# Earlier prefetch of the first sample-attention key pages: key slot placement over the weight ring, and the waits on the sync and gpsimd queues

A Trainium2 kernel in raw Bass, reviewed for correctness before it was run.

## The reference

~~~python
import jax, jax.numpy as jnp
from jax import lax
import numpy as np
D_MODEL = 2048
BATCH = 1
SEQ = 512
DEPTH = 1
DEC_BATCH = 8
DEC_SEQ = 4
PAST_LEN = 2048
PAGE_SIZE = 128
EPS = 1e-6
D_RNN = D_MODEL // 2
LRU_BLOCKS = 16
LRU_BLOCK_W = D_RNN // LRU_BLOCKS
CONV_W = 4
LRU_C = 8.0
MLA_HEADS = 16
Q_LORA = D_MODEL // 4
KV_LORA = D_MODEL // 8
NOPE_DIM = 128
ROPE_DIM = 64
V_DIM = 128
ROPE_THETA = 10000.0
Q_BLOCK = 128
MEM_TOKENS = 256
MEM_HEADS = 4
MEM_HEAD_DIM = D_MODEL // 8
N_BRANCH = 3
PEER_HEADS = 8
PEER_KEYS = 128
PEER_EXPERTS = PEER_KEYS * PEER_KEYS
PEER_KEY_DIM = 128
PEER_TOPK = 16
PEER_BLOCK = 128
kernel_name = "hybrid_rglru_mla_mem_peer_step"
def rmsnorm(x, g):
    xf = x.astype(jnp.float32)
    y = xf * lax.rsqrt(jnp.mean(xf * xf, axis=-1, keepdims=True) + EPS)
    return (y * g.astype(jnp.float32)).astype(x.dtype)
def rope(x, pos):
    half = ROPE_DIM // 2
    inv = ROPE_THETA ** (-jnp.arange(half, dtype=jnp.float32) / half)
    ang = pos.astype(jnp.float32)[:, None] * inv[None, :]
    ang = ang.reshape((ang.shape[0],) + (1,) * (x.ndim - 3) + (half,))
    cos, sin = jnp.cos(ang).astype(x.dtype), jnp.sin(ang).astype(x.dtype)
    x1, x2 = x[..., :half], x[..., half:]
    return jnp.concatenate([x1 * cos - x2 * sin, x1 * sin + x2 * cos], axis=-1)
def causal_conv(xr, conv0, conv_w, conv_b):
    s = xr.shape[1]
    xcat = jnp.concatenate([conv0.astype(xr.dtype), xr], axis=1)
    out = conv_b + sum(xcat[:, k:k + s] * conv_w[k] for k in range(CONV_W))
    return out, xcat[:, s:]
def rglru(xc, h0, w_rec_a, b_rec_a, w_rec_x, b_rec_x, lru_lambda):
    b, s, _ = xc.shape
    xf = xc.astype(jnp.float32)
    xb = xf.reshape(b, s, LRU_BLOCKS, LRU_BLOCK_W)
    r = jax.nn.sigmoid(jnp.einsum('bsni,nij->bsnj', xb, w_rec_a.astype(jnp.float32)).reshape(b, s, D_RNN) + b_rec_a.astype(jnp.float32))
    i = jax.nn.sigmoid(jnp.einsum('bsni,nij->bsnj', xb, w_rec_x.astype(jnp.float32)).reshape(b, s, D_RNN) + b_rec_x.astype(jnp.float32))
    log_a = -LRU_C * r * jax.nn.softplus(-lru_lambda.astype(jnp.float32))
    a = jnp.exp(log_a)
    u = jnp.sqrt(-jnp.expm1(2.0 * log_a)) * (i * xf)
    def step(h, au):
        a_t, u_t = au
        h = a_t * h + u_t
        return h, h
    h_last, hs = lax.scan(step, h0.astype(jnp.float32), (jnp.swapaxes(a, 0, 1), jnp.swapaxes(u, 0, 1)))
    return jnp.swapaxes(hs, 0, 1).astype(xc.dtype), h_last.astype(xc.dtype)
def mla_attend(q_abs, q_pe, ckv, kpe, q_pos, k_pos):
    scale = (NOPE_DIM + ROPE_DIM) ** -0.5
    def one_block(blk):
        qa, qp, pos = blk
        s = (jnp.einsum('bqhc,bkc->bhqk', qa, ckv).astype(jnp.float32)
             + jnp.einsum('bqhr,bkr->bhqk', qp, kpe).astype(jnp.float32)) * scale
        s = jnp.where(k_pos[None, :] <= pos[:, None], s, -jnp.inf)
        p = jax.nn.softmax(s, axis=-1).astype(ckv.dtype)
        return jnp.einsum('bhqk,bkc->bqhc', p, ckv)
    b, sq = q_abs.shape[:2]
    if sq > Q_BLOCK and sq % Q_BLOCK == 0:
        nb = sq // Q_BLOCK
        def split(t):
            return jnp.moveaxis(t.reshape((b, nb, Q_BLOCK) + t.shape[2:]), 1, 0)
        o = lax.map(one_block, (split(q_abs), split(q_pe), q_pos.reshape(nb, Q_BLOCK)))
        return jnp.moveaxis(o, 0, 1).reshape(q_abs.shape)
    return one_block((q_abs, q_pe, q_pos))
def mem_attend(q, k, v):
    s = jnp.einsum('bshd,bmhd->bhsm', q, k).astype(jnp.float32) * (MEM_HEAD_DIM ** -0.5)
    p = jax.nn.softmax(s, axis=-1).astype(v.dtype)
    return jnp.einsum('bhsm,bmhd->bshd', p, v)
def peer(h, w_peer_query, peer_sub_keys, peer_u, peer_v):
    shp = h.shape
    h2 = h.reshape(-1, D_MODEL)
    t = h2.shape[0]
    nb = -(-t // PEER_BLOCK)
    hp = jnp.pad(h2, ((0, nb * PEER_BLOCK - t), (0, 0))).reshape(nb, PEER_BLOCK, D_MODEL)
    def one_block(hb):
        tb = hb.shape[0]
        q = jnp.einsum('td,dhpk->thpk', hb, w_peer_query)
        s = jnp.einsum('thpk,hpnk->thpn', q, peer_sub_keys).astype(jnp.float32)
        s1, i1 = lax.top_k(s[:, :, 0], PEER_TOPK)
        s2, i2 = lax.top_k(s[:, :, 1], PEER_TOPK)
        cand = (s1[..., :, None] + s2[..., None, :]).reshape(tb, PEER_HEADS, PEER_TOPK * PEER_TOPK)
        cidx = (i1[..., :, None] * PEER_KEYS + i2[..., None, :]).reshape(tb, PEER_HEADS, PEER_TOPK * PEER_TOPK)
        top, sel = lax.top_k(cand, PEER_TOPK)
        idx = jnp.take_along_axis(cidx, sel, axis=-1)
        w = jax.nn.softmax(top, axis=-1)
        act = jax.nn.gelu(jnp.einsum('thkd,td->thk', peer_u[idx], hb).astype(jnp.float32))
        return jnp.einsum('thk,thkd->td', (w * act).astype(hb.dtype), peer_v[idx])
    out = lax.map(one_block, hp)
    return out.reshape(-1, D_MODEL)[:t].reshape(shp)
def hybrid_layer(x, mem_k, mem_v, h0, conv0, ckv_past, krope_past,
                 g_mix, w_in, conv_w, conv_b, w_rec_a, b_rec_a, w_rec_x, b_rec_x, lru_lambda, w_o_lru,
                 g_q_a, w_q_b, g_kv_a, w_kv_b, w_o_mla, w_o_mem, w_out,
                 g_ffn, w_peer_query, peer_sub_keys, peer_u, peer_v, g_final):
    b, s, _ = x.shape
    p_len = ckv_past.shape[1]
    h = rmsnorm(x, g_mix)
    proj = h @ w_in
    offsets = np.cumsum([D_RNN, D_RNN, Q_LORA, KV_LORA + ROPE_DIM, MEM_HEADS * MEM_HEAD_DIM]).tolist()
    xr, gr, qa, kva, qm, gates = jnp.split(proj, offsets, axis=-1)
    xc, conv_last = causal_conv(xr, conv0, conv_w, conv_b)
    y_lru, h_last = rglru(xc, h0, w_rec_a, b_rec_a, w_rec_x, b_rec_x, lru_lambda)
    y_lru = y_lru * jax.nn.gelu(gr)
    q_pos = p_len + jnp.arange(s)
    q = jnp.einsum('bsc,chd->bshd', rmsnorm(qa, g_q_a), w_q_b)
    q_nope, q_pe = q[..., :NOPE_DIM], rope(q[..., NOPE_DIM:], q_pos)
    ckv_new = rmsnorm(kva[..., :KV_LORA], g_kv_a)
    krope_new = rope(kva[..., KV_LORA:], q_pos)
    ckv_all = jnp.concatenate([ckv_past.astype(x.dtype), ckv_new], axis=1)
    krope_all = jnp.concatenate([krope_past.astype(x.dtype), krope_new], axis=1)
    k_pos = jnp.arange(p_len + s)
    q_abs = jnp.einsum('bshn,chn->bshc', q_nope, w_kv_b[..., :NOPE_DIM])
    o_lat = mla_attend(q_abs, q_pe, ckv_all, krope_all, q_pos, k_pos)
    o_mla = jnp.einsum('bshc,chv->bshv', o_lat, w_kv_b[..., NOPE_DIM:]).reshape(b, s, MLA_HEADS * V_DIM)
    o_mem = mem_attend(qm.reshape(b, s, MEM_HEADS, MEM_HEAD_DIM), mem_k, mem_v).reshape(b, s, MEM_HEADS * MEM_HEAD_DIM)
    g_l, g_a, g_m = jnp.split(jax.nn.sigmoid(gates), N_BRANCH, axis=-1)
    merged = g_l * (y_lru @ w_o_lru) + g_a * (o_mla @ w_o_mla) + g_m * (o_mem @ w_o_mem)
    x = x + merged @ w_out
    x = x + peer(rmsnorm(x, g_ffn), w_peer_query, peer_sub_keys, peer_u, peer_v)
    return rmsnorm(x, g_final), ckv_new, krope_new, h_last, conv_last
def setup_inputs(seed: int = 0) -> dict:
    key = jax.random.key(seed)
    ks = jax.random.split(key, 40)
    f32 = jnp.float32
    def nrm(k, shape, scale):
        return jax.random.normal(k, shape, f32) * scale
    def gain(k, d):
        return 1.0 + 0.01 * jax.random.normal(k, (d,), f32)
    n_pages = PAST_LEN // PAGE_SIZE
    n_used = DEC_BATCH * n_pages
    n_pool = n_used + (n_used + 3) // 4
    page_table = jax.random.permutation(ks[0], n_pool)[:n_used].reshape(DEC_BATCH, n_pages).astype(jnp.int32)
    in_width = 2 * D_RNN + Q_LORA + KV_LORA + ROPE_DIM + MEM_HEADS * MEM_HEAD_DIM + N_BRANCH * D_MODEL
    a_c = jax.random.uniform(ks[1], (D_RNN,), f32, minval=0.9, maxval=0.999)
    p_a = a_c ** (1.0 / LRU_C)
    lru_lambda = jnp.log(p_a) - jnp.log1p(-p_a)
    return {
        'x_prompt': nrm(ks[2], (BATCH, SEQ, D_MODEL), 1.0),
        'x_sample': nrm(ks[3], (DEC_BATCH, DEC_SEQ, D_MODEL), 1.0),
        'cache_mla_ckv': nrm(ks[4], (n_pool, PAGE_SIZE, KV_LORA), 1.0),
        'cache_mla_krope': nrm(ks[5], (n_pool, PAGE_SIZE, ROPE_DIM), 1.0),
        'cache_mem_k': nrm(ks[6], (DEC_BATCH, MEM_TOKENS, MEM_HEADS, MEM_HEAD_DIM), 1.0),
        'cache_mem_v': nrm(ks[7], (DEC_BATCH, MEM_TOKENS, MEM_HEADS, MEM_HEAD_DIM), 1.0),
        'state_lru_h': nrm(ks[8], (DEC_BATCH, D_RNN), 0.5),
        'state_lru_conv': nrm(ks[9], (DEC_BATCH, CONV_W - 1, D_RNN), 1.0),
        'page_table': page_table,
        'mem_prompt': nrm(ks[10], (BATCH, MEM_TOKENS, D_MODEL), 1.0),
        'g_mix': gain(ks[11], D_MODEL),
        'w_in': nrm(ks[12], (D_MODEL, in_width), D_MODEL ** -0.5),
        'conv_w': nrm(ks[13], (CONV_W, D_RNN), CONV_W ** -0.5),
        'conv_b': nrm(ks[14], (D_RNN,), 0.01),
        'w_rec_a': nrm(ks[15], (LRU_BLOCKS, LRU_BLOCK_W, LRU_BLOCK_W), LRU_BLOCK_W ** -0.5),
        'b_rec_a': nrm(ks[16], (D_RNN,), 0.01),
        'w_rec_x': nrm(ks[17], (LRU_BLOCKS, LRU_BLOCK_W, LRU_BLOCK_W), LRU_BLOCK_W ** -0.5),
        'b_rec_x': nrm(ks[18], (D_RNN,), 0.01),
        'lru_lambda': lru_lambda,
        'w_o_lru': nrm(ks[19], (D_RNN, D_MODEL), D_RNN ** -0.5),
        'g_q_a': gain(ks[20], Q_LORA),
        'w_q_b': nrm(ks[21], (Q_LORA, MLA_HEADS, NOPE_DIM + ROPE_DIM), Q_LORA ** -0.5),
        'g_kv_a': gain(ks[22], KV_LORA),
        'w_kv_b': nrm(ks[23], (KV_LORA, MLA_HEADS, NOPE_DIM + V_DIM), KV_LORA ** -0.5),
        'w_o_mla': nrm(ks[24], (MLA_HEADS * V_DIM, D_MODEL), (MLA_HEADS * V_DIM) ** -0.5),
        'g_mem': gain(ks[25], D_MODEL),
        'w_mem_k': nrm(ks[26], (D_MODEL, MEM_HEADS, MEM_HEAD_DIM), D_MODEL ** -0.5),
        'w_mem_v': nrm(ks[27], (D_MODEL, MEM_HEADS, MEM_HEAD_DIM), D_MODEL ** -0.5),
        'w_o_mem': nrm(ks[28], (MEM_HEADS * MEM_HEAD_DIM, D_MODEL), (MEM_HEADS * MEM_HEAD_DIM) ** -0.5),
        'w_out': nrm(ks[29], (D_MODEL, D_MODEL), D_MODEL ** -0.5),
        'g_ffn': gain(ks[30], D_MODEL),
        'w_peer_query': nrm(ks[31], (D_MODEL, PEER_HEADS, 2, PEER_KEY_DIM), D_MODEL ** -0.5),
        'peer_sub_keys': nrm(ks[32], (PEER_HEADS, 2, PEER_KEYS, PEER_KEY_DIM), PEER_KEY_DIM ** -0.5),
        'peer_u': nrm(ks[33], (PEER_EXPERTS, D_MODEL), D_MODEL ** -0.5),
        'peer_v': nrm(ks[34], (PEER_EXPERTS, D_MODEL), PEER_HEADS ** -0.5),
        'g_final': gain(ks[35], D_MODEL),
    }
def reference(x_prompt, x_sample, cache_mla_ckv, cache_mla_krope, cache_mem_k, cache_mem_v,
              state_lru_h, state_lru_conv, page_table, mem_prompt,
              g_mix, w_in, conv_w, conv_b, w_rec_a, b_rec_a, w_rec_x, b_rec_x, lru_lambda, w_o_lru,
              g_q_a, w_q_b, g_kv_a, w_kv_b, w_o_mla, g_mem, w_mem_k, w_mem_v, w_o_mem, w_out,
              g_ffn, w_peer_query, peer_sub_keys, peer_u, peer_v, g_final):
    weights = (g_mix, w_in, conv_w, conv_b, w_rec_a, b_rec_a, w_rec_x, b_rec_x, lru_lambda, w_o_lru,
               g_q_a, w_q_b, g_kv_a, w_kv_b, w_o_mla, w_o_mem, w_out,
               g_ffn, w_peer_query, peer_sub_keys, peer_u, peer_v, g_final)
    dt = x_prompt.dtype
    b = x_prompt.shape[0]
    mn = rmsnorm(mem_prompt, g_mem)
    mem_k_prompt = jnp.einsum('bmd,dhk->bmhk', mn, w_mem_k)
    mem_v_prompt = jnp.einsum('bmd,dhk->bmhk', mn, w_mem_v)
    y_prompt, ckv_prompt, krope_prompt, lru_h_prompt, lru_conv_prompt = hybrid_layer(
        x_prompt, mem_k_prompt, mem_v_prompt,
        jnp.zeros((b, D_RNN), dt), jnp.zeros((b, CONV_W - 1, D_RNN), dt),
        jnp.zeros((b, 0, KV_LORA), dt), jnp.zeros((b, 0, ROPE_DIM), dt), *weights)
    db = x_sample.shape[0]
    ckv_past = cache_mla_ckv[page_table].reshape(db, -1, KV_LORA)
    krope_past = cache_mla_krope[page_table].reshape(db, -1, ROPE_DIM)
    y_sample, ckv_sample, krope_sample, lru_h_sample, lru_conv_sample = hybrid_layer(
        x_sample, cache_mem_k, cache_mem_v, state_lru_h, state_lru_conv, ckv_past, krope_past, *weights)
    return (y_prompt, y_sample, ckv_prompt, krope_prompt, mem_k_prompt, mem_v_prompt,
            lru_h_prompt, lru_conv_prompt, ckv_sample, krope_sample, lru_h_sample, lru_conv_sample)
_drawn_inputs = setup_inputs
def setup_inputs(seed=0):
    import zlib
    import numpy as np
    out = dict(_drawn_inputs(seed))
    spreads = {}
    factors = {'g_mix': 4.391,
     'b_rec_a': 41.909,
     'b_rec_x': 30.55,
     'g_q_a': 8.0,
     'g_kv_a': 6.3,
     'g_mem': 15.282,
     'g_ffn': 12.156,
     'g_final': 33.813,
     'conv_b': 4.848}
    for name, (base, spread) in spreads.items():
        noise = np.random.default_rng([zlib.crc32(name.encode()), seed]).standard_normal(out[name].shape)
        drawn = base * np.exp(spread * noise) if base else spread * noise
        out[name] = __import__('jax').numpy.asarray(drawn.astype(out[name].dtype))
    for name, factor in factors.items():
        out[name] = (out[name] * factor).astype(out[name].dtype)
    return out
~~~

## The kernel before

This version passed the check below.

Parts that the change does not touch are left out, as marked.

~~~python
from contextlib import ExitStack
import numpy as np
import concourse.bass as bass
from concourse import mybir
F32 = mybir.dt.float32
U32 = mybir.dt.uint32
I32 = mybir.dt.int32
ALU = mybir.AluOpType
ACT = mybir.ActivationFunctionType
AX = mybir.AxisListType
ds = bass.ds
P = 128
D = 2048
SETUP = 16 * 12
KD = D // P
SEQ = 512
NB = 8
NS = 4
SAMP = NB * NS
T = SEQ + SAMP
HALF = T // 2
NRNN = 8
MLA_H = 16
ROPE = 64
PAGES = 16
PAST = PAGES * P
PAIRED = NB // 2
KSLOTS, VSLOTS = 5, 8
MEM = 256
MEM_H = 4
PH = 8
TOPK = 16
EPS = 1e-6
MLA_SCALE = (128 + 64) ** -0.5
MEM_SCALE = 256 ** -0.5
GELU_A = 0.044715
GELU_S = 0.7978845608028654
SLOT = 2048
NROWS = 4
DENSE = 2
EXPERTS = 128 * 128
TILES = {3: 128, 4: 32, 2: 128, 0: 128, 1: 128}
A_TILES, B_TILES = (3, 4), (0, 1, 2)
A_LO, A_N, B_N = 3 * P, P + SAMP, 3 * P
PAIRS = (3, 4, 2, 0, 1)
JOBS = (("u", 3), ("u", 4), ("v", 3), ("v", 4), ("u", 2), ("v", 2), ("v", 0), ("v", 1))
FINAL = (3, 4, 2, 0, 1)
HELD = 88
AHEAD = 48
CHUNK = 32
NBUF = 5
SIX = 126
WRING = 3
RING = 5
TILE = 2048
GR, QM, QA, CKV, KROPE, XR, NPROJ = 0, 8, 16, 20, 22, 23, 31
HT = 0
PROJ = HT + KD * T
OMLA = PROJ + (NPROJ + 1) * T
RINGAT = OMLA + KD * T
SCR = RINGAT + RING * SLOT
NSCR = 7032
ARENA = SCR + NSCR
MN = OMLA
MEMK = MN + KD * MEM
MEMV = MEMK + 8 * MEM
PROJ_ORDER = [XR + c for c in range(8)] + [GR + c for c in range(8)] + [QA, QA + 1, QA + 2, QA + 3, CKV, CKV + 1, KROPE] + [QM + c for c in range(8)]
def proj_pair(n):
    return n % 3 if n < 16 else (n + 1) % 2
class Count:
    def __init__(self, sem):
        self.sem, self.base, self.k, self.i, self.per = sem, 0, 0, None, 0
    def value(self):
        n = self.base + self.k
        return n if self.i is None else self.i * self.per + n
    def up(self, eng, ins):
        self.k += 1
        ins.then_inc(self.sem, 1)
        eng.wait_ge(self.sem, self.value())
    def enter(self, i, per):
        self.base += self.k
        self.k, self.i, self.per = 0, i, per
    def leave(self, n):
        assert self.k == self.per, (self.sem, self.k, self.per)
        self.base += n * self.per
        self.k, self.i = 0, None
class Stream:
    def __init__(self):
        self.n, self.last, self.landed, self.plan = 0, {}, [0] * RING, {}
    def stage(self, name, per, times, dmas=None):
        dmas = dmas or [1] * per
        slots = [(self.n + j) % RING for j in range(per)]
        before = [self.landed[s] for s in slots]
        slack = max([0] + [self.last[s] - (self.n + j - per) for j, s in enumerate(slots) if s in self.last]) if times > 1 else 0
        free = [self.last.get(s, -1) + 1 for s in slots]
        self.plan[name] = dict(base=self.n, per=per, times=times, slots=slots, before=before,
                               step=[16 * d for d in dmas], slack=slack, free=free)
        if times > 1:
            assert per <= RING
        for s, d in zip(slots, dmas):
            self.landed[s] += 16 * d * times
        for j, s in enumerate(slots):
            self.last[s] = self.n + per * (times - 1) + j
        self.n += per * times
CACHE_ORDER = ["cache_k0"] + [f"cache_{x}" for b in range(NB - 1) for x in (f"k{b + 1}", f"v{b}")] + [f"cache_v{NB - 1}"]
def cache_used(name):
    return NPROJ + 16 + CACHE_ORDER.index(name) + 1 + RING
def plan_stream():
    st = Stream()
# ... lines 110 to 115 left out
    for name in CACHE_ORDER:
        st.stage(name, 1, 1)
    st.stage("mla", 4, 4)
    st.plan["end"] = dict(base=st.n, landed=list(st.landed))
    return st.plan
PLAN = plan_stream()
U_TILES = 128
STAGES = (("mla_v", 2), ("merge_a", 80), ("out_a", 16), ("query_a", 16), ("merge_b", 80), ("out_b", 16), ("query_b", 16), ("dense", U_TILES))
FIRST, WEIGHTS = {}, 0
# ... lines 125 to 131 left out
def idx_count(t, r):
    return 4 * PAIRS.index(t) + r // 32 + 1
def build(nc, A, O):
    with ExitStack() as ctx:
        def sb(name, shape, dt=F32):
            return ctx.enter_context(nc.sbuf_tensor(name, shape, dt))
        def sem(name):
            return ctx.enter_context(nc.semaphore(name))
        arena = sb("arena", [P, ARENA])
        cst = sb("cst", [P, 128 * 3])
        vec = sb("vec", [P, 184])
        newmask = sb("newmask", [P, NB * SAMP])
        pages = sb("pages", [P, NB * PAGES], I32)
        psum = ctx.enter_context(nc.psum_tensor("psum", [P, 8, 512], F32))
        ident, swap, causal = (cst[:, 128 * n:128 * n + 128] for n in range(3))
        at = {}
        pos = 0
        for name, n in (("g_mix", 16), ("g_mem", 16), ("g_q", 4), ("g_kv", 2), ("conv_w", 32), ("conv_b", 8),
                        ("b_a", 8), ("b_x", 8), ("lam", 8), ("lane", 1), ("g_ffn_col", 16), ("lane32", 1)):
            at[name] = (pos, n)
            pos += n
        NVEC = pos
        for name, n in (("sp4", 8), ("e", 8), ("y2", 8), ("s", 8), ("nm", 4), ("sum", 4), ("rc", 4), ("lane_at", 1), ("nm_s", 1), ("sum_s", 1), ("rc_s", 1)):
            at[name] = (pos, n)
            pos += n
        assert pos <= 184
        def v(name, j=0, n=None):
            o, m = at[name]
            return vec[:, o + j:o + j + (n or m - j)]
        def region(off, *shape):
            n = int(np.prod(shape))
            r = arena[:, off:off + n]
            if len(shape) == 2:
                return r.rearrange("p (a b) -> p a b", a=shape[0])
            if len(shape) == 3:
                return r.rearrange("p (a b c) -> p a b c", a=shape[0], b=shape[1])
            return r
        def halves(ap):
            return ap.rearrange("p (a b) -> p a b", a=2)
        hT = region(HT, KD, T)
        proj = region(PROJ, NPROJ + 1, T)
        omla = region(OMLA, KD, T)
        mn = region(MN, KD, MEM)
        memk = region(MEMK, 8, MEM)
        memv = region(MEMV, 2, 1024)
        key_slots = [region(RINGAT + n * 1536, 4, 384) for n in range(KSLOTS)]
        VALUES = RINGAT + KSLOTS * 1536
        page_rows = pages[:, :].bitcast(U32)
        group_pages = newmask[:, PAIRED * SAMP:PAIRED * SAMP + 4 * NB].bitcast(I32)
        group_rows = newmask[:, PAIRED * SAMP:PAIRED * SAMP + 4 * NB].bitcast(U32)
        value_slots = [region(VALUES + n * 1024, 4, 256) for n in range(VSLOTS)]
        SOFT = VALUES + VSLOTS * 1024
        assert WRING * SLOT <= KSLOTS * 1536 and SOFT + 512 <= SCR + NSCR
        slots = [region(RINGAT + s * SLOT, SLOT) for s in range(RING)]
        cos = region(SCR, T)
        sin = region(SCR + T, T)
        S0 = SCR + 2 * T
        bd = region(S0, 16, P)
        xp = region(S0 + 2048, SEQ + 3)
        xs = region(S0 + 2048 + 520, NB, NS + 3)
        W = SEQ + NB * 5
        T1, T2, T3, RA, RU = (region(S0 + 2048 + 576 + n * W, W) for n in range(5))
        LOUT = S0 + 2048 + 576 + 5 * W
        h0 = region(LOUT, NRNN, NB)
        hlast = region(LOUT + 64, NRNN, NB + 1)
        assert LOUT + 64 + 72 <= SCR + NSCR
        conv_state = region(MEMV + 2048, NRNN, NB * 3)
        clast = region(MEMV + 2048 + 192, NRNN, (NB + 1) * 3)
        mp = region(S0, 4, MEM)
        mpT = region(S0 + 1024, 2, SEQ)
        sp_p = region(S0 + 2048, MEM)
        sp_T = region(S0 + 2048 + MEM, 2, P)
        x_scale = proj[:, NPROJ, :]
        mem_sq = [region(S0 + 2048 + 576 + n * MEM, MEM) for n in range(8)]
        part_sq = [region(MEMK + n * T, T) for n in range(6)]
        qa_scale, kv_scale = region(MEMK + 6 * T, T), region(S0 + 2048, T)
        assert 8 * MEM <= 4 * W and MEMK + 7 * T <= MEMV + 2048 and T <= 576
        X0 = PROJ + XR * T
        qn = region(X0, 2, T)
        qraw = region(X0 + 2 * T, T)
        qp = region(X0 + 3 * T, T)
        kn = region(X0 + 4 * T, 2, SEQ)
        qabs = region(X0 + 4 * T + 1024, 2, NB, 64)
        assert X0 + 4 * T + 2048 <= OMLA
        vv = region(S0, 4, 256)
        pbuf = region(S0 + 1024, 4, SEQ)
        pT = region(S0 + 1024 + 2048, 4, SEQ)
        qpe = region(X0 + 4 * T + 2048, NB, 64)[0:ROPE]
        ropt = region(S0 + 1024 + 2048 + 2048, T)
        assert S0 + 1024 + 2048 + 2048 + T <= SCR + NSCR and X0 + 4 * T + 2048 + 512 <= OMLA
        spT = region(X0, 17, P)
        os_ = region(X0 + 17 * P, 2, MLA_H * SAMP)
        ob = region(SOFT, 256)
        ckvn = region(SOFT + 256, 256)[0:SAMP]
        assert X0 + 17 * P + 1024 <= X0 + 4 * T + 1024
        sp = region(PROJ + QA * T, PAST + SAMP)
        assert PAST + SAMP <= 4 * T
        ones = sb("ones", [P, P])
        F1 = PROJ + 16 * T
        slot5 = RINGAT + 4 * SLOT
        w_slots = [region(RINGAT + n * SLOT, SLOT) for n in range(WRING)]
        merged_a, merged_b = region(F1, KD, A_N), region(F1, KD, B_N)
        x1_3, x1_4, hf_4 = (region(F1 + KD * A_N + n * D, D) for n in range(3))
        lone = region(SCR, D)
        gain_a = region(slot5, D)
        rows = [region(F1 + KD * B_N, D), region(slot5, D), region(SCR + 2304, D), region(SCR + 2304 + D, D), region(RINGAT + 3 * SLOT, D)]
        hfT_a = omla[:, :, A_LO:T]
        keysT_a = hT[:, :, A_LO:SEQ]
# ... lines 240 to 249 left out
        TK = SCR + 2304 + 2 * D
# ... lines 251 to 254 left out
        tsum_a = region(TK + 4 * P + 2 * SAMP + TOPK, 2 * PH)
        assert TK + 4 * P + 2 * SAMP + TOPK + 2 * PH <= SCR + NSCR
        acts_3, atmp_3 = ones[:, :], pages[:, :].bitcast(F32)
        acts_s, atmp_s, gather4 = newmask[:, 0:32], newmask[:, 32:64], newmask[:, 64:96]
# ... lines 259 to 262 left out
        keysT_b = region(OMLA + KD * B_N, KD, P)
        gain_f = region(RINGAT, D)
        spare = region(OMLA, D)
        acc_s, x1_s = region(PROJ, D), region(PROJ + D, D)
        BK = PROJ + 3 * D
# ... lines 268 to 275 left out
        kept_rest = region(BK + 512, 6, P)
        assert F1 + 2816 + 26 * P == F1 + KD * B_N and BK + D + 2 * B_N <= F1 + 256
        def kept_scores(t, u):
            n = 16 * t + u
            return kept[:, n, :] if n < 26 else kept_rest[:, n - 26, :]
        BX = 3 * D
# ... lines 282 to 286 left out
        atmp_b = region(BX + 1408, 3, P)
        assert BX + 1408 + 384 <= PROJ
        product_buf = region(OMLA + KD * B_N, 2, DENSE, 512)
        v_rows = rows + [hf_b[:, 2, :]]
        acc = [psum[:, 0:4, :], psum[:, 4:8, :]]
        IDX = {3: idx_3, 4: idx_4, 0: idx_b[:, 0, :], 1: idx_b[:, 1, :], 2: idx_b[:, 2, :]}
        WT = {3: w_a[:, 0, :], 4: w_a[:, 1, :], 0: w_b[:, 0, :], 1: w_b[:, 1, :], 2: w_b[:, 2, :]}
        FIN = {3: lone, 4: x1_s, 0: x1_b[:, 0, :], 1: x1_b[:, 1, :], 2: x1_b[:, 2, :]}
        products = nc.dram_tensor("products", (DENSE * P * EXPERTS, 1), F32, kind="Internal").ap()
        product_cols = products.rearrange("(t p e) o -> p t (e o)", t=DENSE, p=P)
        x1_park = nc.dram_tensor("x1_park", (A_N, D), F32, kind="Internal").ap()
        hf4_park = nc.dram_tensor("hf4_park", (SAMP, D), F32, kind="Internal").ap()
# ... lines 299 to 303 left out
            return ap if M < 16 else three(ap)
        def gate(M, j):
            if M < 16:
                return region(SCR + (3 * (M % 2) + j) * A_N, A_N)
            at_ = 12 if j == 2 else 6 * (M % 2) + 3 * j
            return hT[:, at_:at_ + 3, A_LO:SEQ]
        def merge_bank(M, k):
            return psum[:, 2 + 3 * (M % 2) + k, 0:A_N if M < 16 else B_N]
        def gate_bank(M, j):
            return psum[:, (3 * M + j) % 2, 0:A_N if M < 16 else B_N]
        def pair(n):
            return psum[:, 2 * n:2 * n + 2, 0:HALF]
        S = {}
        def s(name):
            if name not in S:
                S[name] = sem(name)
            return S[name]
        ring_landed = [s(f"ring_landed{j}") for j in range(RING)]
        ring_used = s("ring_used")
        block = ctx.enter_context(nc.Block())
        @block.sync
        def _(sp_):
            eng = sp_
            for k in range(4):
                eng.dma_start(hT[:, 4 * k:4 * k + 4, :], A["x_cols"][:, 4 * k:4 * k + 4, :]).then_inc(s(f"x_landed{k}"), 16)
            def tile(name, j, i, src, n=TILE):
                g = PLAN[name]
                if i is None:
                    eng.wait_ge(ring_used, RING + g["free"][j])
                else:
                    eng.wait_ge(ring_used, i * g["per"] + (RING + g["base"] + j + 1 - g["per"] + g["slack"]))
                eng.dma_start(slots[g["slots"][j]][:, 0:n], src).then_inc(ring_landed[g["slots"][j]], 16)
            for n in range(NPROJ):
                tile(f"proj{n}", 0, None, A["w_proj"][PROJ_ORDER[n]])
            for j in range(8):
                tile(f"mem_k{j}", 0, None, A["w_mem_k"][j])
            for j in range(8):
                tile(f"mem_v{j}", 0, None, A["w_mem_v"][j])
            for name in CACHE_ORDER:
                tile(name, 0, None, A["mem_kT" if name[6] == "k" else "mem_v"][int(name[7:])])
            with eng.Fori(0, 4) as i:
                for j in range(4):
                    src = A["w_mla_a" if j % 2 == 0 else "w_mla_b"][ds(i * 2 + j // 2, 1)].squeeze(0)
                    tile("mla", j, i, src, TILE if j % 2 == 0 else 1024)
            eng.wait_ge(s("pages_ready"), 1)
            eng.wait_ge(ring_used, PLAN["end"]["base"] + RING)
            for n in range(4 * PAIRED):
                c = 2 * n + 1
                at_ = (2 * (n // 4) + 1) * PAGES + 4 * (n % 4)
                firsts = [eng.value_load(page_rows[0:1, at_ + j:at_ + j + 1], min_val=0, max_val=(N_POOL - 1) * P) for j in range(4)]
                if c >= KSLOTS:
                    eng.wait_ge(s("keys_used"), (c - KSLOTS) // 2 + 1)
                for j, row in enumerate(firsts):
                    eng.dma_start(key_slots[c % KSLOTS][:, j, :], A["pool_keys"][ds(row, P)]).then_inc(ring_landed[3 + n % 2], 16)
            eng.wait_ge(s("keys_used"), 4 * PAIRED)
            def weights(stage, i, src):
                n = FIRST[stage] + i
                if n >= WRING:
                    eng.wait_ge(s("w_used"), n - WRING + 1)
                eng.dma_start(w_slots[n % WRING], src).then_inc(ring_landed[n % WRING], 16)
            for i in range(2):
                weights("mla_v", i, A["w_mla_v"][i])
            for i in range(80):
                weights("merge_a", i, A["w_merge"][i])
            for i in range(16):
                weights("out_a", i, A["w_out"][i])
            for i in range(16):
                weights("query_a", i, A["w_query"][i])
            for i in range(80):
                weights("merge_b", i, A["w_merge"][i])
            for i in range(16):
                weights("out_b", i, A["w_out"][i])
            for i in range(16):
                weights("query_b", i, A["w_query"][i])
            for n in range(U_TILES):
                weights("dense", n, A["u_cols"][n])
            for turn, t in enumerate(FINAL):
                eng.wait_ge(s("y_done"), turn + 1)
                n = TILES[t]
                eng.dma_start(O["y_tok"][t * P:t * P + n, :], FIN[t][0:n]).then_inc(s("y_stored"), 16)
            eng.wait_ge(s("y_stored"), 80)
        first_row, c = {}, 0
        for job in JOBS:
            first_row[job] = c
            c += TILES[job[1]]
        V0 = first_row["v", 2]
        V_ROWS = len(v_rows)
        def buffer_of(c):
            if c < SIX:
                return c % (NBUF + 1)
            return (c - SIX) % NBUF if c < V0 else (c - V0) % V_ROWS
        places, used_by, landings = [], {}, [0] * V_ROWS
        for c in range(first_row[JOBS[-1]] + TILES[JOBS[-1][1]]):
            b = buffer_of(c)
            landings[b] += 16
            places.append((b, landings[b], used_by.get(b)))
            used_by[b] = c
        def place(c):
            b, landed, _before = places[c]
            return lone if b == NBUF and c < SIX else v_rows[b], s(f"row_landed{b}"), landed
        @block.gpsimd
        def _(pool):
            pool.wait_ge(s("x_rms"), 1)
            pool.wait_ge(ring_used, 31 + RING)
            for k in range(KD):
                pool.tensor_tensor(hT[:, k, :], hT[:, k, :], x_scale, ALU.mult).then_inc(s("x_normed"), 1)
            pool.wait_ge(ring_used, PLAN["end"]["base"] + RING)
            pool.wait_ge(s("pages_ready"), 1)
            def even_keys(n):
                c = 2 * n
                if c >= KSLOTS:
                    pool.wait_ge(s("keys_used"), (c - KSLOTS) // 2 + 1)
                pool.sem_inc(s("turn"), 1)
                for j in range(4):
                    pg = 2 * (n // 4) * PAGES + 4 * (n % 4) + j
                    pool.indirect_dma_start(key_slots[c % KSLOTS][:, j, :], None, A["pool_keys"],
                                            bass.IndirectOffsetOnAxis(ap=page_rows[:, pg:pg + 1], axis=0))\
                        .then_inc(s(f"keys_in{n % 3}"), 16)
            def pair_values(pair_):
                for c in range(8 * pair_, 8 * pair_ + 8):
                    g, e = c % 8 // 2, c % 2
                    if pair_ >= 1:
                        pool.wait_ge(s("values_used"), 4 * (pair_ - 1) + g + 1)
                    G = 4 * (2 * pair_ + e) + g
                    pool.indirect_dma_start(value_slots[c % VSLOTS].rearrange("p j n -> p (j n)"), None, A["pool_values"],
                                            bass.IndirectOffsetOnAxis(ap=group_rows[:, G:G + 1], axis=0))\
                        .then_inc(s(f"values_in{g // 2}"), 16)
            for pair_ in range(PAIRED):
                for g in range(4):
                    if pair_ == 0 and g == 3:
                        pool.wait_ge(s("mla_out"), 17)
                        pair_values(0)
                    even_keys(4 * pair_ + g)
                if pair_ >= 1:
                    pair_values(pair_)
            asked = 0
            for table, t in JOBS:
                if (table, t) == ("u", 4):
                    pool.wait_ge(s("idx_ready"), idx_count(4, 127))
                    for q in range(4):
                        pool.dma_start(idx_s[32 * q:32 * q + 32], idx_4[0:SAMP, 32 * q:32 * q + 32]).then_inc(s("spread"), 16)
                    pool.wait_ge(s("spread"), 128)
                if (table, t) == ("v", 4):
                    pool.wait_ge(s("w_a_ready"), 1)
                    for q in range(4):
                        pool.dma_start(w_s[32 * q:32 * q + 32], w_a[0:SAMP, 1, 32 * q:32 * q + 32]).then_inc(s("spread"), 16)
                n = TILES[t]
                idx = idx_s if t == 4 else IDX[t]
                for r in range(n):
                    c = first_row[table, t] + r
                    row, landed, _n = place(c)
                    if table == "u" and t != 4 and r % 32 == 0:
                        pool.wait_ge(s("idx_ready"), idx_count(t, r))
                    if (table, t, r) == ("v", 0, 0):
                        pool.wait_ge(s("idx_ready"), idx_count(1, 127))
                    before = places[c][2]
                    if c >= V0 and before < V0:
                        pool.wait_ge(s("rows_used"), V0 if places[c][0] == NBUF else before + 1)
                    elif before is not None:
# ... lines 463 to 474 left out
                    if (table, t, r) == ("v", 2, HELD):
                        pool.wait_ge(s("products_stored0"), 256)
                        pool.wait_ge(s("products_stored1"), 256)
                        pool.wait_ge(s("idx_ready"), idx_count(1, 127))
                    if table == "v" and t in (2, 0, 1):
                        if t == 2:
                            upto = max(0, AHEAD * (r + 1 - HELD) // (n - HELD))
# ... lines 482 to 489 left out
        def _(pe):
            mm = nc.tensor.matmul
            def use(name, j, i=None):
                g = PLAN[name]
                n = g["before"][j] + g["step"][j]
                pe.wait_ge(ring_landed[g["slots"][j]], n if i is None else i * g["step"][j] + n)
                return slots[g["slots"][j]]
            def spin(bank, n, width=512):
                for _ in range(n):
# ... lines 499 to 513 left out
            def project(n):
                w = use(f"proj{n}", 0)
                if n >= 3:
                    stored = n - 2 if n < 17 else n - 1
                    pe.wait_ge(s("proj_stored"), stored + RING)
                for k in range(KD):
                    last = cols(pair(proj_pair(n)), w[:, k * P:(k + 1) * P], hT[:, k, :], k == 0, k == KD - 1)
                last.then_inc(ring_used, 1)
            def mem_sums(lo, hi):
                for k in range(lo, hi):
# ... lines 524 to 538 left out
            pe.wait_ge(s("mem_inv"), 1)
            pe.wait_ge(s("proj_stored"), 15 + RING)
            for c in range(6):
                lru_gates(c)
# ... lines 543 to 556 left out
            pe.wait_ge(s("mem_normed"), KD)
            pe.wait_ge(s("proj_stored"), 30 + RING)
            for j in range(8):
                w = use(f"mem_k{j}", 0)
                if j >= 2:
                    pe.wait_ge(s("memk_stored"), j - 1)
                for k in range(KD):
                    last = mm(psum[:, j % 2, 0:MEM], w[:, k * P:(k + 1) * P], mn[:, k, :], start=(k == 0), stop=(k == KD - 1))
                last.then_inc(ring_used, 1)
            pe.wait_ge(s("memk_stored"), 8)
            pe.wait_ge(s("proj_stored"), NPROJ + RING)
            for n in range(2):
                for q in range(4):
                    w = use(f"mem_v{4 * n + q}", 0).rearrange("p (k n) -> p k n", k=4)
                    for m in range(2):
                        for k in range(4):
                            last = mm(psum[:, 2 * n + m, :], mn[:, 4 * q + k, m * P:(m + 1) * P], w[:, k, :],
                                      start=(q == 0 and k == 0), stop=(q == 3 and k == 3))
                    last.then_inc(ring_used, 1)
            pe.wait_ge(s("memv_stored"), 4)
            pe.wait_ge(s("memk_stored"), 8)
# ... lines 578 to 586 left out
            def cache_score(b):
# ... lines 588 to 590 left out
                for h in range(MEM_H):
                    for c in range(2):
                        last = mm(psum[32 * h:32 * h + 32, 3, 0:MEM], proj[:, QM + 2 * h + c, SEQ:T], kT[:, 2 * h + c, :],
                                  start=(c == 0), stop=(c == 1), tile_position=(0, 32 * h))
                last.then_inc(ring_used, 1)
            def mem_turn(u):
                pe.wait_ge(s("mem_probs"), u + 1)
# ... lines 598 to 615 left out
            def cache_weigh(b):
                vc = use(f"cache_v{b}", 0).rearrange("p (m n) -> p m n", m=2)
                pe.wait_ge(s("smem_pT"), b + 1)
                for h in range(MEM_H):
                    for m in range(2):
                        last = mm(psum[32 * h:32 * h + 32, 6, 0:256], sp_T[:, m, 32 * h:32 * h + 32], vc[:, m, h * 256:(h + 1) * 256],
                                  start=(b == 0 and m == 0), stop=(b == NB - 1 and m == 1), tile_position=(0, 32 * h),
                                  skip_group_check=True)
                last.then_inc(ring_used, 1)
            mem_score(0)
            mem_score(1)
# ... lines 627 to 644 left out
            def query(n, m):
                wa = use("mla", 2 * (n % 2), n // 2)
                for k in range(4):
                    last = cols(pair((0, 1, 3)[m]), wa[:, (4 * m + k) * P:(4 * m + k + 1) * P], proj[:, QA + k, :],
# ... lines 649 to 655 left out
            for n in range(8):
                wa = use("mla", 2 * (n % 2), n // 2)
                pe.wait_ge(s("q_stored"), n * 3 + 1)
                for e in range(2):
# ... lines 660 to 666 left out
                query(n, 2)
                wb = use("mla", 2 * (n % 2) + 1, n // 2)
                pe.wait_ge(s("q_stored"), n * 3 + 2)
                def values(lo, hi):
# ... lines 671 to 676 left out
                pe.wait_ge(s("q_stored"), n * 3 + 3)
                mm(pair(3)[:, 0, :], swap, qraw[:, 0:HALF], start=True, stop=True).then_inc(ring_used, 1)
                mm(pair(3)[:, 1, :], swap, qraw[:, HALF:T], start=True, stop=True).then_inc(s("q_swapped"), 1)
                values(2, 4).then_inc(s("kv_ready"), 1)
                if n >= 1:
                    pe.wait_ge(s("q_turned"), n * 3)
                for e in range(2):
                    for c in range(2):
                        last = mm(psum[:, 4, (2 * e + c) * SAMP:(2 * e + c + 1) * SAMP],
                                  wb[:, 512 + 256 * e + P * c:512 + 256 * e + P * c + P], qn[:, e, SEQ:T], start=True, stop=True)
                last.then_inc(ring_used, 1)
                def turn(q):
                    pe.wait_ge(s("mla_probs"), n * 8 + q + 1)
# ... lines 690 to 742 left out
            for p in range(PAIRED):
# ... lines 744 to 747 left out
                for g in range(4):
                    n = 4 * p + g
                    pe.wait_ge(s(f"keys_in{n % 3}"), 64 * (n // 3 + 1))
                    pe.wait_ge(ring_landed[3 + n % 2], PLAN["end"]["landed"][3 + n % 2] + 64 * (n // 2 + 1))
                    kv = [key_slots[(2 * n + e) % KSLOTS] for e in range(2)]
                    for c in range(2):
                        for e in range(2):
# ... lines 755 to 762 left out
                def weigh_pages(g):
                    pe.wait_ge(s("smla_pT"), 5 * p + g + 1)
                    if g == 0 and p >= 1:
                        pe.wait_ge(s("smla_stored"), p)
                    pe.wait_ge(s(f"values_in{g // 2}"), 64 * (p + 1))
# ... lines 768 to 789 left out
            def weight(n):
                pe.wait_ge(ring_landed[n % WRING], PLAN["end"]["landed"][n % WRING] + 16 * (n // WRING + 1))
                return w_slots[n % WRING]
            pe.wait_ge(s("smla_stored"), PAIRED)
# ... lines 794 to 844 left out
            for n in range(4):
                for q in range(4):
                    w = weight(FIRST["out_a"] + 4 * n + q).rearrange("p (k n) -> p k n", k=4)
                    if q == 0 and n >= 2:
                        pe.wait_ge(s("x1_stored"), 2 * (n - 2) + 1)
                    for k in range(4):
                        mm(psum[:, 4 + 2 * (n % 2), :], merged_a[:, 4 * q + k, 0:P], w[:, k, :],
                           start=(q == 0 and k == 0), stop=(q == 3 and k == 3))
                    if q == 0 and n >= 2:
                        pe.wait_ge(s("x1_stored"), 2 * (n - 2) + 2)
                    for k in range(4):
                        last = mm(psum[32 * k:32 * k + 32, 5 + 2 * (n % 2), :], merged_a[:, 4 * q + k, P:P + SAMP], w[:, k, :],
                                  start=(q == 0), stop=(q == 3), tile_position=(0, 32 * k), skip_group_check=True)
                    last.then_inc(s("w_used"), 1)
                    if q == 0 and n >= 1:
                        turn_a(n - 1)
            turn_a(3)
# ... lines 862 to 893 left out
            for n in range(4):
                for q in range(4):
# ... lines 896 to 898 left out
                    for t in B_TILES:
                        if q == 0 and n >= 2:
                            pe.wait_ge(s("x1_stored"), 8 + 3 * (n - 2) + t + 1)
                        for k in range(4):
                            last = mm(psum[:, 3 * (n % 2) + t, :], merged_b[:, 4 * q + k, t * P:(t + 1) * P], w[:, k, :],
                                      start=(q == 0 and k == 0), stop=(q == 3 and k == 3))
                    last.then_inc(s("w_used"), 1)
                    if q < 3 and n >= 1:
                        turn_b(n - 1, (q,))
            turn_b(3)
# ... lines 909 to 927 left out
            for n in range(U_TILES):
                b, k0 = n // 4, 4 * (n % 4)
                w = weight(FIRST["dense"] + n).rearrange("p (k n) -> p k n", k=4)
                for t in range(DENSE):
                    if k0 == 0 and b >= 2:
                        pe.wait_ge(s("products_copied"), DENSE * (b - 2) + t + 1)
                    elif k0 == 0 and t == 0:
# ... lines 935 to 945 left out
        def _(act):
# ... lines 947 to 982 left out
            def conv_input(c):
                act.wait_ge(s("proj_stored"), c + 1 + RING)
                if c >= 1:
                    act.wait_ge(s("conv_done"), c)
# ... lines 987 to 1017 left out
            for k in range(4):
                act.wait_ge(s("proj_stored"), 17 + k + RING)
                a_(part_sq[k], proj[:, QA + k, :], ACT.Square).then_inc(s("qa_squared"), 1)
            for k in range(2):
                act.wait_ge(s("proj_stored"), 21 + k + RING)
                a_(part_sq[4 + k], proj[:, CKV + k, :], ACT.Square).then_inc(s("kv_squared"), 1)
            lru(5)
# ... lines 1025 to 1030 left out
            for c in range(8):
                act.wait_ge(ring_used, 32 + c + RING)
                a_(memk[:, c, :], psum[:, c % 2, 0:MEM], ACT.Copy).then_inc(s("memk_stored"), 1)
            act.wait_ge(s("lru_done"), NRNN)
# ... lines 1035 to 1041 left out
            for n in range(2):
                act.wait_ge(ring_used, 43 + 4 * n + RING)
                for m in range(2):
                    a_(memv[:, m, n * 512:(n + 1) * 512], psum[:, 2 * n + m, :], ACT.Copy).then_inc(s("memv_stored"), 1)
# ... lines 1046 to 1069 left out
            for b in range(NB):
# ... lines 1071 to 1075 left out
                if b >= 1:
                    act.wait_ge(ring_used, cache_used(f"cache_v{b - 1}"))
                a_(sp_T, psum[:, 7, 0:256].rearrange("p (m n) -> p m n", m=2), ACT.Copy).then_inc(s("smem_pT"), 1)
                if b < NB - 1:
# ... lines 1080 to 1247 left out
        def _(dve):
            V = nc.vector
# ... lines 1250 to 1279 left out
            def keep_proj(n):
                dve.wait_ge(ring_used, n + 1 + RING)
                V.tensor_tensor(halves(proj[:, PROJ_ORDER[n], :]), pair(proj_pair(n)), halves(x_scale), ALU.mult).then_inc(s("proj_stored"), 1)
            dve.wait_ge(s("lam_exp"), 1)
# ... lines 1284 to 1297 left out
            def conv(c):
                x = proj[:, XR + c, :]
                xsamp = x[:, SEQ:T].rearrange("p (b k) -> p b k", b=NB)
                dve.wait_ge(s("proj_stored"), c + 1 + RING)
                do(V.tensor_copy(clast[:, c, 0:3], x[:, SEQ - 3:SEQ]))
                do(V.tensor_copy(clast[:, c, 3:].rearrange("p (b k) -> p b k", b=NB), xsamp[:, :, 1:]))
# ... lines 1304 to 1354 left out
            for c in range(6):
                lru(c)
                keep_proj(16 + 2 * c)
                keep_proj(17 + 2 * c)
            dve.wait_ge(s("proj_stored"), 23 + RING)
            norm("qa", pair(2), halves(qa_scale), 4, 512, lambda k: halves(proj[:, QA + k, :]), "g_q")
            norm("kv", pair(3), halves(kv_scale), 2, 256, lambda k: halves(proj[:, CKV + k, :]), "g_kv")
# ... lines 1362 to 1388 left out
            def cache_max(b):
                dve.wait_ge(ring_used, cache_used(f"cache_k{b}"))
                neg_max(psum[:, 3, 0:MEM], v("nm_s"), MEM_SCALE, s("smem_max"))
            def cache_norm(b):
# ... lines 1393 to 1401 left out
            for b in range(NB):
# ... lines 1403 to 1410 left out
                if b % 2 == 1:
                    dve.wait_ge(s("mem_pv"), b + 1)
                    for c in range(2):
                        V.tensor_copy(proj[:, QM + b - 1 + c, 0:SEQ], psum[:, 4 + c, :]).then_inc(s("mem_out"), 1)
            dve.wait_ge(ring_used, cache_used(f"cache_v{NB - 1}"))
            V.tensor_copy(sp_p, psum[:, 6, 0:256]).then_inc(s("smem_probs"), 1)
            dve.wait_ge(s("smem_turned"), NB + 1)
# ... lines 1418 to 1420 left out
            PER = 2 * (1 + 16)
            with dve.Fori(0, 4) as i:
                own.enter(i, 2 * (8 + 8 + 8) + 2 * 1)
                for e2 in range(2):
# ... lines 1425 to 1430 left out
                    for u in range(9):
                        if u == 1:
                            dve.wait_ge(s("q_turned"), n * 3 + 2)
                            dve.wait_ge(ring_used, i * 4 + (PLAN["mla"]["base"] + 2 * e2 + 2 + RING))
                            for e in range(2):
                                for c in range(2):
# ... lines 1437 to 1799 left out
def layouts(np, inp):
# ... lines 1801 to 1810 left out
    A = {"x_cols": feat(x_tok)}
# ... lines 1812 to 1870 left out
    where = np.concatenate([np.arange(SEQ), PAST + np.tile(np.arange(NS), NB)]).astype(np.float32)
# ... lines 1872 to 1876 left out
    A["steps"] = np.tile(np.arange(TOPK, dtype=np.float32), (P, 1))
    return A
N_POOL = 160
OUTS = {"y_tok": (T, D), "ckv": (P, 2, T), "krope": (ROPE, T), "memk": (P, 8, MEM), "memv": (P, 2, 1024),
        "h_last": (P, 8, NB + 1), "conv_last": (P, 8, (NB + 1) * 3)}
def kernel(**inputs):
# ... lines 1883 to 1886 left out
    A = {k: nc.dram_tensor("in_" + k, a.shape, mybir.dt.from_np(a.dtype), kind="ExternalInput").ap() for k, a in arrays.items()}
    O = {k: nc.dram_tensor("out_" + k, shape, F32, kind="ExternalOutput").ap() for k, shape in OUTS.items()}
# ... lines 1889 to 1901 left out
~~~

## The change

The sample attention reads paged keys into five slots that overlay the weight ring, and until now every key load waited for the last MLA weight tile to be released. The MLA stage uses only ring slots 3, 4, 0 and 1, so the key slots are permuted to place the first ones on memory that is free or released early. The first gpsimd gather may then start once the memory-cache tiles are done. The next gather and the first sync load start when the last tile in ring slot 3 is released, and the remaining loads keep the old wait. The aim is to hide the latency of the first page loads behind the MLA stage.

~~~diff
--- before.py
+++ after.py
@@ -173,9 +173,10 @@
         omla = region(OMLA, KD, T)
         mn = region(MN, KD, MEM)
         memk = region(MEMK, 8, MEM)
         memv = region(MEMV, 2, 1024)
-        key_slots = [region(RINGAT + n * 1536, 4, 384) for n in range(KSLOTS)]
+        key_slots = [region(RINGAT + n * 1536, 4, 384) for n in (3, 2, 4, 0, 1)]
+        assert len(key_slots) == KSLOTS and PLAN["mla"]["slots"] == [3, 4, 0, 1]
         VALUES = RINGAT + KSLOTS * 1536
         page_rows = pages[:, :].bitcast(U32)
         group_pages = newmask[:, PAIRED * SAMP:PAIRED * SAMP + 4 * NB].bitcast(I32)
         group_rows = newmask[:, PAIRED * SAMP:PAIRED * SAMP + 4 * NB].bitcast(U32)
@@ -345,11 +346,12 @@
                 for j in range(4):
                     src = A["w_mla_a" if j % 2 == 0 else "w_mla_b"][ds(i * 2 + j // 2, 1)].squeeze(0)
                     tile("mla", j, i, src, TILE if j % 2 == 0 else 1024)
             eng.wait_ge(s("pages_ready"), 1)
-            eng.wait_ge(ring_used, PLAN["end"]["base"] + RING)
             for n in range(4 * PAIRED):
                 c = 2 * n + 1
+                if n < 2:
+                    eng.wait_ge(ring_used, PLAN["end"]["base"] + RING if n else PLAN["mla"]["base"] + 13 + RING)
                 at_ = (2 * (n // 4) + 1) * PAGES + 4 * (n % 4)
                 firsts = [eng.value_load(page_rows[0:1, at_ + j:at_ + j + 1], min_val=0, max_val=(N_POOL - 1) * P) for j in range(4)]
                 if c >= KSLOTS:
                     eng.wait_ge(s("keys_used"), (c - KSLOTS) // 2 + 1)
@@ -406,12 +408,16 @@
             pool.wait_ge(s("x_rms"), 1)
             pool.wait_ge(ring_used, 31 + RING)
             for k in range(KD):
                 pool.tensor_tensor(hT[:, k, :], hT[:, k, :], x_scale, ALU.mult).then_inc(s("x_normed"), 1)
-            pool.wait_ge(ring_used, PLAN["end"]["base"] + RING)
+            pool.wait_ge(ring_used, PLAN["mla"]["base"] + RING)
             pool.wait_ge(s("pages_ready"), 1)
             def even_keys(n):
                 c = 2 * n
+                if n == 1:
+                    pool.wait_ge(ring_used, PLAN["mla"]["base"] + 13 + RING)
+                if n == 2:
+                    pool.wait_ge(ring_used, PLAN["end"]["base"] + RING)
                 if c >= KSLOTS:
                     pool.wait_ge(s("keys_used"), (c - KSLOTS) // 2 + 1)
                 pool.sem_inc(s("turn"), 1)
                 for j in range(4):
~~~

## The check

The check is the build for the chip, then a run in the instruction-level simulator with its race detector on. The run must end, and the outputs must be finite and agree with the reference within bounds. The ways it can end:

A. it passes
B. a data race: two accesses to the same memory (SBUF, PSUM or DRAM) that nothing orders, a PSUM bank conflict among them
C. a semaphore race: a wait that different increments can meet, or an increment or clear that is not ordered with a wait and can change what the wait sees
D. deadlock or hang: instructions wait on each other for ever, whether the build finds the cycle, the simulator stops, or the run times out
E. NaN or inf turns up in an output or on the way
F. wrong values: finite, but they differ from the reference by more than the check allows
G. a read of memory that was never written or still holds another tile's data, or an access out of bounds
H. the build refuses the kernel: no space, an operand or instruction that the hardware rules do not allow, or a check of the builder such as low-precision accumulation
I. the chip stops the program with an error

## The review, before the run

Overlay of key slots on the ring is the first risk. Columns are relative to `RINGAT`. Ring slots are 2048 wide: slot 0 is 0–2048, 1 is 2048–4096, 2 is 4096–6144, 3 is 6144–8192, 4 is 8192–10240. With the order `(3, 2, 4, 0, 1)` the key slots become:
- `key_slots[0]`: 4608–6144, inside ring slot 2.
- `key_slots[1]`: 3072–4608, upper half of slot 1 and the start of slot 2.
- `key_slots[2]`: 6144–7680, inside slot 3.
- `key_slots[3]`: 0–1536, inside slot 0.
- `key_slots[4]`: 1536–3072, slots 0 and 1.

MLA placement: 31 + 16 + 16 tiles precede it, so its base is 63. 63 % 5 = 3 gives `[3, 4, 0, 1]`, and the new assert holds. Slot 2 last holds tile 62, `cache_v7`.

Release counts: each head pair `n` on PE adds two to `ring_used`, one on the `swap` matmul after `query(n, 2)` and one after the last `wb` matmul. The DVE wait `base + 2 * e2 + 2 + RING` with `i * 4` agrees. So +13 is the release of `wa` for `n = 6`, the fourth and last tile in slot 3. This is the count the existing `tile` formula would use for a fifth trip: 16 + 1 − 4 = 13.

Each early load against its wait:
- `even_keys(0)` waits for base + RING = 68, which equals `cache_used("cache_v7")`. PE has finished slot 2 and MLA never writes it. Safe.
- `even_keys(1)`, c = 2, needs slot 3 and waits for +13. Safe.
- `even_keys(2)`, c = 4, needs slots 0 and 1 (+15 and +16) and waits for the end, +16. Safe.
- Sync `n = 0`, c = 1, writes 3072–4608 at +13, while slot 1 may still be loading or being read for `n = 7`. That tile is loaded with `1024`, so it covers 2048–3072. The visible `wb` reads stop at 512 + 256 + 128 + 128 = 1024. The ranges touch but do not overlap. Safe.
- Sync `n = 1`, c = 3, needs slot 0 and waits for the end. The conditional parses as (end + RING) if `n`, else (base + 13 + RING).

Semaphores: sync `n = 0` increments `ring_landed[3]`, which PE also waits on for MLA tiles. The Trainium skill, "DMA: Bandwidth & Descriptors", warns that two DMAs in flight on one semaphore can satisfy a wait too early. Here +13 comes after PE's last `use("mla", 0, 3)`, including the one in `query(6, 2)`, so the tile's 16 has landed and been waited on. `n = 7` uses slots 0 and 1. `ring_landed[4]` is reused only after the end. `keys_in0..2` and their targets 64·(n//3 + 1) are unchanged.

Slot reuse: c = 5 and 6 wait for `keys_used` 1, c = 7 and 8 for 2, c = 9 for 3. PE reads `key_slots[(2 * n + e) % KSLOTS]`, so the permutation is the same for writers and reader. The later `w_slots` loads still wait for all 16 `keys_used`.

Deadlock: between the `x_normed` loop and the gathers gpsimd does nothing the MLA stage needs. Sync has issued all 16 MLA tiles before its new wait. `mla_out` and `pair_values(0)` keep their place, and the value slots start at 7680, clear of every key slot.

Index data: both queues still wait for `pages_ready` before reading `page_rows`. `group_rows` is first read after `mla_out` 17, as before.

Numerics, shapes and dtypes do not change. No uninitialised read is added.

Least trust: the omitted code. Three things there could matter: a reader of ring slot 2 during MLA (for instance inside `spin`), a consumer of `turn` that relied on the old end-of-ring meaning, or a write to `pages` ordered only through the end of the ring. No shown line suggests any of them.

A 87%, B 5%, C 3%, D 1%, E 0.5%, F 1.5%, G 1%, H 0.5%, I 0.5%.

Forecast: A.

## The result

The version passed the check. It also gave the right result on a Trainium2 chip.

## An earlier try

An earlier version of this change failed with a semaphore race:

~~~text
SemaphoreRace: PE (I-9631) waits for semaphore $103 ring_landed3 >= 256, which can be met by SP (I-198) (incremented it to 256) and also by SP (I-283) (incremented it to 320): on hardware the wait may pass after either.
~~~

From that version to this one:

~~~diff
--- before.py
+++ after.py
@@ -343,20 +343,20 @@
             for name in CACHE_ORDER:
                 tile(name, 0, None, A["mem_kT" if name[6] == "k" else "mem_v"][int(name[7:])])
             with eng.Fori(0, 4) as i:
                 for j in range(4):
                     src = A["w_mla_a" if j % 2 == 0 else "w_mla_b"][ds(i * 2 + j // 2, 1)].squeeze(0)
                     tile("mla", j, i, src, TILE if j % 2 == 0 else 1024)
             eng.wait_ge(s("pages_ready"), 1)
             for n in range(4 * PAIRED):
                 c = 2 * n + 1
-                if n == 1:
-                    eng.wait_ge(ring_used, PLAN["end"]["base"] + RING)
+                if n < 2:
+                    eng.wait_ge(ring_used, PLAN["end"]["base"] + RING if n else PLAN["mla"]["base"] + 13 + RING)
                 at_ = (2 * (n // 4) + 1) * PAGES + 4 * (n % 4)
                 firsts = [eng.value_load(page_rows[0:1, at_ + j:at_ + j + 1], min_val=0, max_val=(N_POOL - 1) * P) for j in range(4)]
                 if c >= KSLOTS:
                     eng.wait_ge(s("keys_used"), (c - KSLOTS) // 2 + 1)
                 for j, row in enumerate(firsts):
                     eng.dma_start(key_slots[c % KSLOTS][:, j, :], A["pool_keys"][ds(row, P)]).then_inc(ring_landed[3 + n % 2], 16)
             eng.wait_ge(s("keys_used"), 4 * PAIRED)
             def weights(stage, i, src):
                 n = FIRST[stage] + i
~~~

## Which parts matter

Each of these was run through the same check:

- the change without its part at lines 349 to 352 (from `eng.wait_ge(ring_used, PLAN["end"]["base"] + RING)`) of the kernel before: passed the check
- the change without its part at lines 410 to 410 (from `pool.wait_ge(ring_used, PLAN["end"]["base"] + RING)`) of the kernel before: passed the check
- the change without its part at lines 414 to 414 (from `if c >= KSLOTS:`) of the kernel before: failed with a data race ("RaceCondition: Single-core race (core 0) / WRITE(arena) without proper synchronization with prior op READ(arena) which is PE instruction #1504, but this WRITE is only synchronized with PE instructions through #1502. The current op is SDMA packets on SWDGE queue 0 (qPoolDynamic) engines 0,1,2,3,4,5,6,7,8,9,10,11,12,13,14,15 (#4 on engine 0). / Prior Instruction I-8925 :  PE Matmult out=[dt.float32@psum_set+512:[[4096, 128], [1, 272]]] in=[dt.float32@arena_set+17680:[[52088, 128], [1, 272]], dt.float32@arena_set+40960:[[52088, 128], [1, 128]]] start_tensor")

## Why

The change holds because each early load is matched to a release of the ring bytes it overwrites. The one early load that shares a semaphore with MLA tiles is also ordered behind the waits on that semaphore.

**Shared semaphore.** Sync's `n = 0` key load increments `ring_landed[3 + n % 2]`, which is `ring_landed[3]`. The tiles before MLA number 31 + 16 + 16 = 63, and twelve of them (3, 8, ..., 58) land in slot 3, giving 192. The four MLA tiles in slot 3 raise it to 256, and the four key loads raise it to 320. These are the two numbers in the earlier try's error: `ring_landed3 >= 256` met by an increment to 256 and by one to 320.

In that try, apart from `pages_ready`, the load had only the order of the sync queue. The last MLA tile (`i = 3`, `j = 3`) waits for 3·4 + (5 + 63 + 4 − 4 + 0) = 80, which is base + 12 + RING. At that count PE may still be waiting for 256. With 240 landed, 16 from key loads could satisfy the wait before the tile itself arrives.

The new wait, `PLAN["mla"]["base"] + 13 + RING`, is 81, one release later. PE releases twice per `n`, so +13 is the `swap` matmul of `n = 6`. It follows `query(6, 2)`, the last use of slot 3, since `n = 7` takes slots 0 and 1. Every wait for 256 is then past.

**Sync's `n = 0` bytes.** The load writes columns 3072–4608 after `RINGAT`. Slot 1 holds MLA tiles of width `1024`, columns 2048–3072, and slot 2 is free once `cache_v7` is released. By this count the load needed +13 for the semaphore, not for memory; the earlier try was reported only for the semaphore. A full-width tile there would overlap (not run).

**Gather `n = 0`.** It writes 4608–6144, inside slot 2, which MLA never uses. Its wait, 63 + 5 = 68, equals `cache_used("cache_v7")`. With the old slot order it would write slot 0, which MLA fills (not run).

**Gathers `n = 1` and `n = 2`.** `key_slots[2]` is 6144–7680, inside slot 3, and `key_slots[4]` is 1536–3072, across slots 0 and 1. Their waits are +13 and the end of the ring.

The run without these waits failed with a data race, `this WRITE is only synchronized with PE instructions through #1502`. The matmul in that message reads `arena_set+40960`. `RINGAT` is 34816, so that is `RINGAT` + 6144, the start of slot 3 and of `key_slots[2]`. Its other input, 17680, is `PROJ + QA*T` + 272, the second half of `proj[:, QA]`. It is therefore a `query` matmul with `m = 0`, `k = 0`, and the conflicting write is the first page of gather `n = 1`.

**Value slots.** They start at 7680 and so overlap ring slots 3 and 4. Gpsimd's old wait before all gathers covered them. Now `even_keys(2)` waits for the end of the ring, and `pair_values(0)` follows it in program order, behind `mla_out`.

**Independent halves.** Restoring the old blanket wait on sync alone, or on gpsimd alone, passed. Each queue's early start stands without the other's.

**Not settled.** The left-out run removed the `n == 1` and `n == 2` waits together, and its report concerns slot 3, so the separate need for the `n == 2` wait rests on counting. The slot order alone was not run. No timing is shown, so any gain is unmeasured. The increments of `keys_used` and any consumer of `turn` are in lines left out.

## On a chip

This version also gave the right result on a Trainium2 chip; nothing shown tells how often or under what timing that run was repeated. The Trainium skill, "DMA: Bandwidth & Descriptors", reports that on trn2 two DMAs in flight on one semaphore can let a wait pass before the first has landed. A single right result would therefore not have cleared the earlier try, while the ordering by `ring_used` removes that overlap by construction.

## The review in hindsight

The forecast was right, and the deciding step was the semaphore paragraph: "Here +13 comes after PE's last `use("mla", 0, 3)`, including the one in `query(6, 2)`, so the tile's 16 has landed and been waited on." It treated `ring_landed[3]` as a hazard apart from the bytes, which is where the earlier try failed. It had already found that the bytes "touch but do not overlap", so a review of memory alone could have judged the wait unnecessary.

The check that `even_keys(1)` "needs slot 3 and waits for +13" is borne out by the run without that wait and the `n == 2` one, whose conflicting read lies at the start of slot 3.

One check was incomplete. The review says "the value slots start at 7680, clear of every key slot", but the region at risk there is the weight ring: 7680–8192 lies in slot 3 and 8192–10240 in slot 4. Gpsimd's old wait for the end of the ring covered those writes and was moved. What still covers them is the end-of-ring wait in `even_keys(2)`, which runs before `pair_values(0)` on the same queue; `mla_out` may cover them too, but its increments are in lines left out. The conclusion stands, but that line should have been cited.

## What to carry to other kernels

When a load is moved earlier, check at least two things separately: that the bytes it overwrites are released, and that its increments cannot satisfy an older wait that is still pending on the semaphore it increments. The earlier try had bytes that were free by count, and failed because its increments could satisfy a wait meant for an older tile. When one blanket wait is split into per-load waits, list every later access on that queue that the blanket wait covered, and name the new wait for each; leaving out the gather waits here produced a data race.
